# Pacing of the GpSimd u-row and v-row gathers in the slots before the dense phase

A Trainium2 kernel in raw Bass, reviewed for correctness before it was run.

## The reference

~~~python
import math
import jax, jax.numpy as jnp
from jax import lax
import numpy as np
D_MODEL = 1024
BATCH = 1
SEQ = 1024
DEPTH = 1
D_MIX = 2 * D_MODEL
GLA_HEADS = 4
GLA_DV = D_MIX // 2
GLA_DK = GLA_DV // 2
GLA_HEAD_K = GLA_DK // GLA_HEADS
GLA_HEAD_V = GLA_DV // GLA_HEADS
GLA_GATE_RANK = 16
GLA_GATE_TAU = 16.0
GLA_CHUNK = 64
SSD_DINNER = D_MIX - GLA_DV
SSD_HEADDIM = 64
SSD_HEADS = SSD_DINNER // SSD_HEADDIM
SSD_GROUPS = 2
SSD_HPG = SSD_HEADS // SSD_GROUPS
SSD_STATE = 64
SSD_CONV = 4
SSD_CHUNK = 64
SSD_CONV_DIM = SSD_DINNER + 2 * SSD_GROUPS * SSD_STATE
IN_SIZES = (GLA_DK, GLA_DK, GLA_DV, GLA_DV, GLA_GATE_RANK, SSD_DINNER, SSD_CONV_DIM, SSD_HEADS)
D_IN_PROJ = GLA_DK * 2 + GLA_DV * 2 + GLA_GATE_RANK + SSD_DINNER + SSD_CONV_DIM + SSD_HEADS
MEM_LEN = 256
MEM_HEADS = 4
MEM_HEAD_DIM = D_MODEL // MEM_HEADS
PEER_HEADS = 8
PEER_N_KEYS = 128
PEER_EXPERTS = PEER_N_KEYS * PEER_N_KEYS
PEER_KEY_DIM = 128
PEER_HALF = PEER_KEY_DIM // 2
PEER_TOPK = 16
PEER_BLOCK = 64
DEEPNORM_ALPHA = (2.0 * DEPTH) ** 0.25
DEEPNORM_BETA = (8.0 * DEPTH) ** -0.25
LN_EPS = 1e-5
RMS_EPS = 1e-6
kernel_name = 'hybrid_gla_ssd_peer_deepnorm'
def _split_points(sizes):
    pts, acc = [], 0
    for s in sizes[:-1]:
        acc += s
        pts.append(acc)
    return pts
def layer_norm(x, g, b):
    xf = x.astype(jnp.float32)
    mu = xf.mean(-1, keepdims=True)
    var = jnp.square(xf - mu).mean(-1, keepdims=True)
    return ((xf - mu) * lax.rsqrt(var + LN_EPS) * g + b).astype(x.dtype)
def rms_normalize(x):
    xf = x.astype(jnp.float32)
    return xf * lax.rsqrt(jnp.mean(jnp.square(xf), -1, keepdims=True) + RMS_EPS)
def causal_depthwise_conv(x, w, b):
    c = x.shape[-1]
    y = lax.conv_general_dilated(x, w[:, None, :], window_strides=(1,),
                                 padding=[(SSD_CONV - 1, 0)],
                                 dimension_numbers=('NWC', 'WIO', 'NWC'),
                                 feature_group_count=c)
    return y + b
def gla_chunked(q, k, v, log_a):
    bsz, s, nh, dk = q.shape
    dv = v.shape[-1]
    L = GLA_CHUNK
    nc = s // L
    def to_chunks(t):
        return t.reshape(bsz, nc, L, nh, t.shape[-1]).transpose(1, 0, 3, 2, 4)
    qc, kc, vc, gc = to_chunks(q), to_chunks(k), to_chunks(v), to_chunks(log_a)
    causal = jnp.tril(jnp.ones((L, L), dtype=bool))
    def step(state, inp):
        qi, ki, vi, gi = inp
        b = jnp.cumsum(gi.astype(jnp.float32), axis=2)
        diff = b[:, :, :, None, :] - b[:, :, None, :, :]
        decay = jnp.exp(jnp.where(causal[:, :, None], diff, -jnp.inf))
        scores = jnp.einsum('bhtd,bhsd,bhtsd->bhts', qi, ki, decay)
        o = (jnp.einsum('bhts,bhse->bhte', scores, vi)
             + jnp.einsum('bhtd,bhde->bhte', qi * jnp.exp(b), state))
        b_last = b[:, :, -1:, :]
        state = (jnp.exp(b_last[:, :, 0, :, None]) * state
                 + jnp.einsum('bhsd,bhse->bhde', ki * jnp.exp(b_last - b), vi))
        return state, o
    state0 = jnp.zeros((bsz, nh, dk, dv), jnp.float32)
    _, o = lax.scan(step, state0, (qc, kc, vc, gc))
    return o.transpose(1, 0, 3, 2, 4).reshape(bsz, s, nh, dv)
def segsum(a):
    L = a.shape[-1]
    cs = jnp.cumsum(a, -1)
    diff = cs[..., :, None] - cs[..., None, :]
    mask = jnp.tril(jnp.ones((L, L), dtype=bool))
    return jnp.where(mask, diff, -jnp.inf)
def ssd_chunked(x, dt, a_neg, bm, cm):
    bsz, s, ng, nr, p = x.shape
    n = bm.shape[-1]
    L = SSD_CHUNK
    nc = s // L
    x = x.reshape(bsz, nc, L, ng, nr, p)
    dt = dt.reshape(bsz, nc, L, ng, nr)
    bm = bm.reshape(bsz, nc, L, ng, n)
    cm = cm.reshape(bsz, nc, L, ng, n)
    a = (dt * a_neg).transpose(0, 1, 3, 4, 2)
    a_cum = jnp.cumsum(a, -1)
    lmat = jnp.exp(segsum(a))
    xdt = x * dt[..., None]
    cb = jnp.einsum('bclgn,bcsgn->bcgls', cm, bm)
    y_diag = jnp.einsum('bcgls,bcgrls,bcsgrp->bclgrp', cb, lmat, xdt)
    decay_states = jnp.exp(a_cum[..., -1:] - a_cum)
    states = jnp.einsum('bcsgn,bcgrs,bcsgrp->bcgrpn', bm, decay_states, xdt)
    chunk_decay = jnp.exp(a_cum[..., -1])
    def step(h, inp):
        st, dec = inp
        return dec[..., None, None] * h + st, h
    h0 = jnp.zeros((bsz, ng, nr, p, n), jnp.float32)
    _, h_prev = lax.scan(step, h0, (states.transpose(1, 0, 2, 3, 4, 5), chunk_decay.transpose(1, 0, 2, 3)))
    h_prev = h_prev.transpose(1, 0, 2, 3, 4, 5)
    y_off = jnp.einsum('bclgn,bcgrpn,bcgrl->bclgrp', cm, h_prev, jnp.exp(a_cum))
    return (y_diag + y_off).reshape(bsz, s, ng, nr, p)
def hybrid_mixer(h, w_in, gla_wg2, gla_bg, gla_norm_g, conv_w, conv_b, dt_bias, a_log, d_skip,
                 ssd_norm_g, w_out):
    bsz, s, _ = h.shape
    proj = h @ w_in
    q, k, v, r, g_low, z, xbc, dt_raw = jnp.split(proj, _split_points(IN_SIZES), axis=-1)
    q = q.reshape(bsz, s, GLA_HEADS, GLA_HEAD_K) * (GLA_HEAD_K ** -0.5)
    k = k.reshape(bsz, s, GLA_HEADS, GLA_HEAD_K)
    v = v.reshape(bsz, s, GLA_HEADS, GLA_HEAD_V)
    log_a = jax.nn.log_sigmoid((g_low @ gla_wg2 + gla_bg).astype(jnp.float32)) / GLA_GATE_TAU
    log_a = log_a.reshape(bsz, s, GLA_HEADS, GLA_HEAD_K)
    o = gla_chunked(q, k, v, log_a)
    o = rms_normalize(o) * gla_norm_g * jax.nn.silu(r.reshape(bsz, s, GLA_HEADS, GLA_HEAD_V).astype(jnp.float32))
    o = o.reshape(bsz, s, GLA_DV).astype(h.dtype)
    xbc = jax.nn.silu(causal_depthwise_conv(xbc, conv_w, conv_b))
    xs, bm, cm = jnp.split(xbc, [SSD_DINNER, SSD_DINNER + SSD_GROUPS * SSD_STATE], axis=-1)
    xs = xs.reshape(bsz, s, SSD_GROUPS, SSD_HPG, SSD_HEADDIM)
    bm = bm.reshape(bsz, s, SSD_GROUPS, SSD_STATE)
    cm = cm.reshape(bsz, s, SSD_GROUPS, SSD_STATE)
    dt = jax.nn.softplus((dt_raw + dt_bias).astype(jnp.float32)).reshape(bsz, s, SSD_GROUPS, SSD_HPG)
    a_neg = -jnp.exp(a_log.astype(jnp.float32)).reshape(SSD_GROUPS, SSD_HPG)
    y = ssd_chunked(xs, dt, a_neg, bm, cm) + d_skip.reshape(SSD_GROUPS, SSD_HPG)[..., None] * xs
    y = y.reshape(bsz, s, SSD_DINNER) * jax.nn.silu(z.astype(jnp.float32))
    y = rms_normalize(y.reshape(bsz, s, SSD_GROUPS, SSD_DINNER // SSD_GROUPS)).reshape(bsz, s, SSD_DINNER)
    y = (y * ssd_norm_g).astype(h.dtype)
    return jnp.concatenate([o, y], axis=-1) @ w_out
def memory_cross_attention(h, mem, wq, wk, wv, wo):
    bsz, s, _ = h.shape
    m = mem.shape[1]
    q = (h @ wq).reshape(bsz, s, MEM_HEADS, MEM_HEAD_DIM)
    k = (mem @ wk).reshape(bsz, m, MEM_HEADS, MEM_HEAD_DIM)
    v = (mem @ wv).reshape(bsz, m, MEM_HEADS, MEM_HEAD_DIM)
    scores = jnp.einsum('bshd,bmhd->bhsm', q, k).astype(jnp.float32) * (MEM_HEAD_DIM ** -0.5)
    p = jax.nn.softmax(scores, axis=-1).astype(v.dtype)
    o = jnp.einsum('bhsm,bmhd->bshd', p, v).reshape(bsz, s, MEM_HEADS * MEM_HEAD_DIM)
    return o @ wo
def peer_ffn(h, w_q, sub_keys, u, v):
    bsz, s, d = h.shape
    q = (h @ w_q).reshape(bsz, s, PEER_HEADS, 2, PEER_HALF).astype(jnp.float32)
    scores = jnp.einsum('bshpd,pkd->bshpk', q, sub_keys.astype(jnp.float32))
    s_top, i_top = lax.top_k(scores, PEER_TOPK)
    cand = (s_top[..., 0, :, None] + s_top[..., 1, None, :]).reshape(bsz, s, PEER_HEADS, PEER_TOPK * PEER_TOPK)
    best, c_idx = lax.top_k(cand, PEER_TOPK)
    i1 = jnp.take_along_axis(i_top[..., 0, :], c_idx // PEER_TOPK, axis=-1)
    i2 = jnp.take_along_axis(i_top[..., 1, :], c_idx % PEER_TOPK, axis=-1)
    expert = i1 * PEER_N_KEYS + i2
    gates = jax.nn.softmax(best, axis=-1)
    nb = s // PEER_BLOCK
    def blocks(t):
        return t.reshape(bsz, nb, PEER_BLOCK, *t.shape[2:]).swapaxes(0, 1)
    def per_block(inp):
        xb, eb, gb = inp
        act = jnp.einsum('bthkd,btd->bthk', u[eb], xb).astype(jnp.float32)
        w = (gb * jax.nn.gelu(act, approximate=False)).astype(v.dtype)
        return jnp.einsum('bthk,bthkd->btd', w, v[eb])
    out = lax.map(per_block, (blocks(h), blocks(expert), blocks(gates)))
    return out.swapaxes(0, 1).reshape(bsz, s, d)
def setup_inputs(seed: int = 0) -> dict:
    key = jax.random.key(seed)
    ks = jax.random.split(key, 32)
    f32 = jnp.float32
    def nrm(k, shape, scale):
        return jax.random.normal(k, shape, f32) * scale
    def gain(k, n):
        return 1.0 + nrm(k, (DEPTH, n), 0.02)
    dt0 = jnp.exp(jax.random.uniform(ks[7], (DEPTH, SSD_HEADS), f32, math.log(1e-3), math.log(1e-1)))
    return {
        'x': nrm(ks[0], (BATCH, SEQ, D_MODEL), 1.0),
        'mem': nrm(ks[1], (BATCH, MEM_LEN, D_MODEL), 1.0),
        'w_in': nrm(ks[2], (DEPTH, D_MODEL, D_IN_PROJ), D_MODEL ** -0.5),
        'gla_wg2': nrm(ks[3], (DEPTH, GLA_GATE_RANK, GLA_DK), GLA_GATE_RANK ** -0.5),
        'gla_bg': nrm(ks[4], (DEPTH, GLA_DK), 0.1),
        'gla_norm_g': gain(ks[5], GLA_HEAD_V),
        'ssd_conv_w': nrm(ks[6], (DEPTH, SSD_CONV, SSD_CONV_DIM), SSD_CONV ** -0.5),
        'ssd_conv_b': nrm(ks[8], (DEPTH, SSD_CONV_DIM), 0.02),
        'ssd_dt_bias': dt0 + jnp.log(-jnp.expm1(-dt0)),
        'ssd_a_log': jnp.log(jax.random.uniform(ks[9], (DEPTH, SSD_HEADS), f32, 1.0, 16.0)),
        'ssd_d': 1.0 + nrm(ks[10], (DEPTH, SSD_HEADS), 0.02),
        'ssd_norm_g': gain(ks[11], SSD_DINNER),
        'w_out': nrm(ks[12], (DEPTH, D_MIX, D_MODEL), DEEPNORM_BETA * D_MIX ** -0.5),
        'ln1_g': gain(ks[13], D_MODEL),
        'ln1_b': nrm(ks[14], (DEPTH, D_MODEL), 0.02),
        'ca_wq': nrm(ks[15], (DEPTH, D_MODEL, D_MODEL), D_MODEL ** -0.5),
        'ca_wk': nrm(ks[16], (DEPTH, D_MODEL, D_MODEL), D_MODEL ** -0.5),
        'ca_wv': nrm(ks[17], (DEPTH, D_MODEL, D_MODEL), D_MODEL ** -0.5),
        'ca_wo': nrm(ks[18], (DEPTH, D_MODEL, D_MODEL), DEEPNORM_BETA * D_MODEL ** -0.5),
        'ln2_g': gain(ks[19], D_MODEL),
        'ln2_b': nrm(ks[20], (DEPTH, D_MODEL), 0.02),
        'peer_wq': nrm(ks[21], (DEPTH, D_MODEL, PEER_HEADS * PEER_KEY_DIM), D_MODEL ** -0.5),
        'peer_keys': nrm(ks[22], (DEPTH, 2, PEER_N_KEYS, PEER_HALF), PEER_HALF ** -0.5),
        'peer_u': nrm(ks[23], (DEPTH, PEER_EXPERTS, D_MODEL), D_MODEL ** -0.5),
        'peer_v': nrm(ks[24], (DEPTH, PEER_EXPERTS, D_MODEL), DEEPNORM_BETA),
        'ln3_g': gain(ks[25], D_MODEL),
        'ln3_b': nrm(ks[26], (DEPTH, D_MODEL), 0.02),
    }
def reference(x, mem, w_in, gla_wg2, gla_bg, gla_norm_g, ssd_conv_w, ssd_conv_b, ssd_dt_bias,
              ssd_a_log, ssd_d, ssd_norm_g, w_out, ln1_g, ln1_b, ca_wq, ca_wk, ca_wv, ca_wo,
              ln2_g, ln2_b, peer_wq, peer_keys, peer_u, peer_v, ln3_g, ln3_b):
    h = x
    for l in range(DEPTH):
        mix = hybrid_mixer(h, w_in[l], gla_wg2[l], gla_bg[l], gla_norm_g[l], ssd_conv_w[l],
                           ssd_conv_b[l], ssd_dt_bias[l], ssd_a_log[l], ssd_d[l], ssd_norm_g[l], w_out[l])
        h = layer_norm(DEEPNORM_ALPHA * h + mix, ln1_g[l], ln1_b[l])
        ca = memory_cross_attention(h, mem, ca_wq[l], ca_wk[l], ca_wv[l], ca_wo[l])
        h = layer_norm(DEEPNORM_ALPHA * h + ca, ln2_g[l], ln2_b[l])
        ff = peer_ffn(h, peer_wq[l], peer_keys[l], peer_u[l], peer_v[l])
        h = layer_norm(DEEPNORM_ALPHA * h + ff, ln3_g[l], ln3_b[l])
    return h
_drawn_inputs = setup_inputs
def setup_inputs(seed=0):
    import zlib
    import numpy as np
    out = dict(_drawn_inputs(seed))
    spreads = {}
    factors = {'gla_norm_g': 3.15, 'ssd_d': 7.57, 'ln3_g': 7.871, 'ln3_b': 7.861, 'ssd_norm_g': 2.701}
    for name, (base, spread) in spreads.items():
        noise = np.random.default_rng([zlib.crc32(name.encode()), seed]).standard_normal(out[name].shape)
        drawn = base * np.exp(spread * noise) if base else spread * noise
        out[name] = __import__('jax').numpy.asarray(drawn.astype(out[name].dtype))
    for name, factor in factors.items():
        out[name] = (out[name] * factor).astype(out[name].dtype)
    return out
~~~

## The kernel before

This version passed the check below.

Parts that the change does not touch are left out, as marked.

~~~python
from contextlib import ExitStack
import math
import concourse.bass as bass
from concourse import mybir
F32 = mybir.dt.float32
F32R = mybir.dt.float32r
U32 = mybir.dt.uint32
BF16 = mybir.dt.bfloat16
ALU = mybir.AluOpType
ACT = mybir.ActivationFunctionType
AX = mybir.AxisListType.X
P = 128
SEQ = 1024
D = 1024
TILES = SEQ // P
KC = D // P
MEM = 256
HEADS_CA = 4
MEM_SCALE = (D // HEADS_CA) ** -0.5
PHEADS = 8
NKEYS = 128
TOPK = 16
PICKS = PHEADS * TOPK
LAG = TOPK + 4
U_NEAR = 5
U_RING = 8
V_NEAR = 8
V_RING = 8
V_QUADS = 2
KEYS_ROW = 2
QUAD = 32
SIDE = 4
FINAL = TOPK
ALPHA = 2.0 ** 0.25
LN_EPS = 1e-5
LEAST = -3.0e38
GLA_BLOCKS = 4
GATE_TAU = 16.0
Q_SCALE = P ** -0.5
RANK = 16
LOWS = 64
DT_ROW = 32
HEADS_SSD = 16
XBC_BLOCKS = 10
CONV = 4
KINDS = 6
LEVELS = 7
RMS_EPS = 1e-6
MIX_STEPS = 5
W_SOON = 10
BANDS = ((0, 2, 16), (2, 2, 8), (4, 4, 4), (8, 8, 2))
CELLS = sum(rows * width for _, rows, width in BANDS)
FIRST_HEADS = 3
CHUNKS = 40
GATES_CHUNK = 39
FRONT_STAGES = 58
FRONTS_AT = 20
SPAN = 45
STAGE_SLOTS = 45
CHUNK_SLOTS = 43
VALUES_AT = 1
KEEP_AT = STAGE_SLOTS + CHUNK_SLOTS + 1
STAGE_AT = {0: 0, 2: 1, 13: 10, 14: 11, 16: 13, 17: 14, 18: 15, 20: 16, 31: 25, 33: 26, 34: 27, 35: 28, 36: 29, 38: 30,
            40: 31, 51: 40, 53: 41, 54: 42, 56: 44, **{4 + q: 2 + q for q in range(8)}, **{22 + q: 17 + q for q in range(8)},
            **{42 + q: 32 + q for q in range(8)}}
GATHERED = 6
DENSE = TILES - GATHERED
DT = DENSE * P
KEPT = 6
HALF_KEYS = NKEYS // 2
TOKENS = 8
GROUPS = DT // TOKENS
GROUP_TICKS = GROUPS
HALF_TICKS = GROUP_TICKS + 2 * HALF_KEYS
SPREAD_PACE = 2
HALF_UNITS = SPREAD_PACE * GROUP_TICKS + 2 * HALF_KEYS
STREAM = 3
WEIGHED = 3
WT_STEPS = 3
NEAR_AT = 8
TAIL_STEPS = 3
def allocators(nc, ctx):
    def sb(name, shape, dt):
        return ctx.enter_context(nc.sbuf_tensor(name, shape, dt))
    def psum(name, shape, dt):
        return ctx.enter_context(nc.psum_tensor(name, shape, dt))
    def sem(name):
        return ctx.enter_context(nc.semaphore(name))
    return sb, psum, sem
ARENA = 10768
ARENA2 = 8320
ARENA3 = 4096
WIDTH = GLA_BLOCKS * P
def rounded(nc, name, shape):
    with nc.sbuf_tensor(name, shape, F32R) as twin:
# ... lines 96 to 99 left out
def shared_memory(nc, sb, sem):
    return dict(x_r=rounded(nc, "x_parts", [P, 2, KC, SEQ]), tables_r=rounded(nc, "tables_rounded", [P, 2 * KC * D]),
# ... lines 102 to 104 left out
                arena3_r=rounded(nc, "arena3_rounded", [P, ARENA3]), arena3=sb("arena3", [P, ARENA3], F32),
                far=sb("far_rows", [P, U_RING - U_NEAR + V_RING - V_NEAR, D], F32), ident=sb("ident", [P, P], F32), wv_loaded=sem("wv_loaded"), wo_loaded=sem("wo_loaded"), h1_loaded=sem("h1_loaded"))
def memory_views(shared):
    arena, arena2 = shared["arena"], shared["arena2"]
# ... lines 109 to 157 left out
def project_inputs(nc, a, scanT_dram, nat_dram, csT_dram, scalars, masks, shared):
    with ExitStack() as ctx:
# ... lines 160 to 163 left out
        PARTS = (KC * P,) * 6
# ... lines 165 to 217 left out
        NQK = 2 * GLA_BLOCKS
        NTR = NQK + XBC_BLOCKS
        taps = small_cols[:, GLA_BLOCKS:GLA_BLOCKS + CONV * XBC_BLOCKS]
        NG, PAIRS = GLA_BLOCKS, TILES // 2
        STORED = (NQK, NG)
# ... lines 223 to 605 left out
def mix_tokens(nc, a, scanT_dram, nat_dram, csT_dram, scalars, masks, h1_dram, shared, first_stage_done):
    with ExitStack() as ctx:
# ... lines 608 to 643 left out
        place = dict(X=A, L0=B, L1=C, KB=Dk, L2=A, L3=B, CB=C, OTa=B, OTb=Dk, OUT=B,
                     O=A, SN=Dk, YO=A, YD=C, HN=Dk)
# ... lines 646 to 668 left out
        GROUP_BLOCKS = D // MEM
        N_KEYS = KC // GROUP_BLOCKS
        H1_TURNED, QUERIES, SCORED, VALUED = N_KEYS, N_KEYS + 1, N_KEYS + 3, N_KEYS + 4
        CONSTS = 2 * 16
        skip = masked
        level_terms = (masked, xdt, xend, masked)
        SUMMED = GLA_BLOCKS - 1
# ... lines 676 to 1227 left out
def attend_and_retrieve(nc, a, h1_dram, h2_dram, out, shared, kept):
    with ExitStack() as ctx:
# ... lines 1230 to 1304 left out
        HALF_D = D // 2
# ... lines 1306 to 1310 left out
        GROUP_BLOCKS = D // MEM
# ... lines 1312 to 1314 left out
        VALUES_FREED = tuple(range(-1, KC - 1))
        HEADS, VALUES_TURNED, SCORES_A = 0, 2, 4
        QUERIES, KEY_SCORES, SCORES_B = 5, 6, 7
        SCORE_STEPS = (4, 7, 8, 9, 10, 11, 12, 13)
        VALUE_TABLE = 14
        FIRST_ALL = VALUE_TABLE + KC
        u_landed = [sem(f"u_landed{i}") for i in range(U_RING)]
        v_landed = [sem(f"v_landed{i}") for i in range(V_QUADS)]
        final_landed = [sem(f"final_landed{i}") for i in range(FINAL // SIDE)]
        dot_done = sem("dot_done")
        gelu_done = sem("gelu_done")
        w_ready = sem("w_ready")
        diag_ready = sem("diag_ready")
        v_used = sem("v_used")
        acc_copied = sem("acc_copied")
        h2_stored, h2_loaded, h2_near_ready = sem("h2_stored"), sem("h2_loaded"), sem("h2_near_ready")
        dense_loaded, dense_turned, dense_ready = sem("dense_h2_loaded"), sem("dense_turned"), sem("dense_ready")
        picks_ready, picks_turned, picksT_ready = sem("picks_ready"), sem("picks_turned"), sem("picksT_ready")
        hot_step, hot_ready = sem("hot_step"), sem("hot_ready")
        chosen_made, chosen_ready = sem("chosen_made"), sem("chosen_ready")
        uT_landed = [sem(f"uT_landed{i}") for i in range(STREAM)]
        vb_landed = [sem(f"vb_landed{i}") for i in range(STREAM)]
        uT_used, vb_used = sem("uT_used"), sem("vb_used")
        gelu_d_done, wT_ready = sem("gelu_d_done"), sem("wT_ready")
        vb_h_ready, vb_l_ready = sem("vb_h_ready"), sem("vb_l_ready")
        last_loaded = sem("last_h2_loaded")
        y3_ready = sem("y3_ready")
        y3_stored = sem("y3_stored")
        var3_ready, std3_ready = sem("var3_ready"), sem("std3_ready")
        h1T_made, h1T_ready = sem("h1T_made"), sem("h1T_ready")
        att_made = sem("att_made")
        negmax_ready = sem("negmax_ready")
        probs_exp = sem("probs_exp")
        probs_ready = sem("probs_ready")
        pinv_ready = sem("pinv_ready")
        probsT_made, probsT_ready = sem("probsT_made"), sem("probsT_ready")
        ca_made = sem("ca_made")
        var2_ready, std2_ready = sem("var2_ready"), sem("std2_ready")
        h2_ready = sem("h2_ready")
        h2T_made, h2T_ready = sem("h2T_made"), sem("h2T_ready")
        pq_made, pq_ready = sem("pq_made"), sem("pq_ready")
        keyscores_made, keyscores_ready = sem("keyscores_made"), sem("keyscores_ready")
        gate_logits, gate_exp = sem("gate_logits"), sem("gate_exp")
        idx_ready, idx_v_ready, gates_ready = sem("idx_ready"), sem("idx_v_ready"), sem("gates_ready")
        gates_made = sem("gates_made")
        comb_ready = sem("comb_ready")
        front_step, pick_step = sem("front_step"), sem("pick_step")
        tail_step = sem("tail_step")
        part_kept, part_step = sem("part_kept"), sem("part_step")
        SLOTS = GATHERED * PICKS
        PICKS_AT = FRONTS_AT + (TILES - 2) * SPAN + STAGE_SLOTS + CHUNK_SLOTS + 1
        FROM_SBUF = 3
        TURN_AT = PICKS_AT - CHUNK_SLOTS // 2
        DENSE_AT = PICKS_AT + 2
        DENSE_END = SLOTS - 16
        FIRST_TICK = (SPREAD_PACE * GROUP_TICKS + 3) * (DENSE_END - DENSE_AT) // (2 * HALF_UNITS)
        NEAR_END = DENSE_AT + FIRST_TICK - 4
        def tiles(body, last):
            for t in range(GATHERED):
                body(t, t % 2)
            last(GATHERED, 0)
        def near(t, n):
            slot = PICKS * t + n
            return slot < NEAR_END and n >= (NEAR_AT if t > 0 else 0) or BACK_AT <= slot < BACK_END
        def begins(f):
            return FRONTS_AT + (f - 1) * SPAN
        def stages_at(slot):
            return [(f, n) for f in range(1, TILES) for n, at in sorted(STAGE_AT.items()) if at == slot - begins(f)]
        def chunks_at(slot):
            return [(f, c) for f in range(1, TILES) for c in range(CHUNKS)
                    if c * CHUNK_SLOTS // CHUNKS == slot - begins(f) - STAGE_SLOTS]
        def keeps_at(slot):
            return [(f, slot - begins(f) - KEEP_AT) for f in range(1, GATHERED)
                    if 0 <= slot - begins(f) - KEEP_AT < SIDE * SIDE // 2]
        def tick_slot(tick):
            b, r = tick // HALF_TICKS, tick % HALF_TICKS
            units = b * HALF_UNITS + SPREAD_PACE * min(r, GROUP_TICKS) + max(r - GROUP_TICKS, 0)
            return DENSE_AT + units * (DENSE_END - DENSE_AT) // (2 * HALF_UNITS)
        BACK_AT = tick_slot(HALF_TICKS) + NEAR_AT
        BACK_END = tick_slot(HALF_TICKS + GROUP_TICKS + 3) - 4
        def ticks_at(slot):
            return [tick for tick in range(2 * HALF_TICKS) if tick_slot(tick) == slot]
        def block_tick(i, late):
            b, j = i // HALF_KEYS, i % HALF_KEYS
            return b * HALF_TICKS + GROUP_TICKS + (j if j < 2 else 2 * j - 2) + late
        def split_tick(i):
            b, j = i // HALF_KEYS, i % HALF_KEYS
            return b * HALF_TICKS + GROUP_TICKS + min(2 * j + 1, HALF_KEYS - 2 + j)
        def split_at(tick):
            return [i for i in range(NKEYS) if split_tick(i) == tick]
        def final_place(g):
            return g - (SLOTS - FINAL)
        def h2_there(engine, t):
            if t < 2:
                engine.wait_ge(h2_ready, t + 1)
            else:
                engine.wait_ge(h2_loaded, 16 * (t - 1))
        def u_row(g):
            at = g % U_RING
            return u_near[:, at, :] if at < U_NEAR else far[:, at - U_NEAR, :]
        def v_row(g):
            at = g % V_RING
            if final_place(g) >= 0:
                return final_rows[:, final_place(g), :]
            return v_near[:, at, :]
        def v_signal(g):
            return final_landed[final_place(g) // SIDE] if final_place(g) >= 0 else v_landed[g // SIDE % V_QUADS]
        def spread_row(g):
            at = g % V_RING
            if final_place(g) >= 0:
                return final_spread[:, final_place(g), :]
            return spread_near[:, at, :]
        def lagged(t, s, n):
            return (t, s, n - LAG) if n >= LAG else (t - 1, 1 - s, PICKS + n - LAG)
        with nc.Block() as block:
            @block.sync
            def _(sp):
                def next_h1(f):
                    sp.wait_ge(h2_ready, f)
                    if f >= 2:
                        if f > 2:
                            sp.wait_ge(h2_stored, 16 * (f - 2))
                        sp.wait_ge(h2T_made, f)
                    sp.dma_start(h1[:, :], h1_dram[f]).then_inc(h1_loaded, 16)
                def store_h2(f):
                    sp.wait_ge(h2_ready, f + 1)
                    sp.dma_start(h2_dram[f], pre2).then_inc(h2_stored, 16)
                def load_h2(t):
                    sp.wait_ge(h2_stored, 16 * (t - 1))
                    sp.wait_ge(y3_stored, 16 * (t - 1))
                    sp.dma_start(h2[:, t % 2, :], h2_dram[t]).then_inc(h2_loaded, 16)
                def store_y3(t, turn, source):
                    sp.wait_ge(y3_ready, turn)
                    sp.dma_start(out[t], source).then_inc(y3_stored, 16)
                def load_uT(i):
                    if i == 0:
                        sp.wait_ge(pq_made, TILES)
                    if i >= STREAM:
                        sp.wait_ge(uT_used, i - STREAM + 1)
                    sp.dma_start(uT_ring[:, i % STREAM, :, :], peer_uT[i]).then_inc(uT_landed[i % STREAM], 16)
                def load_vb(i):
                    if i >= STREAM:
                        sp.wait_ge(vb_used, i - STREAM + 1)
                    sp.dma_start(vb_ring[:, i % STREAM, :], peer_v[i * NKEYS:(i + 1) * NKEYS, :]
                                 ).then_inc(vb_landed[i % STREAM], 16)
                def load_dense_h2():
                    sp.wait_ge(h2_stored, 16 * (TILES - 2))
                    sp.wait_ge(ca_made, TILES)
                    sp.dma_start(dense_h2, h2_dram[GATHERED:TILES].rearrange("e p n -> p e n")
                                 ).then_inc(dense_loaded, 16)
                def load_last_h2():
                    sp.wait_ge(chosen_made, 2 * GROUPS)
                    sp.dma_start(last_h2, h2_dram[GATHERED:TILES].rearrange("e p n -> p e n")
                                 ).then_inc(last_loaded, 16)
                for dst, source in ((iota[:, :], a["iota"]), (norm2, a["ln"][:, 0:2, :]), (keys[:, :], a["keysT"])):
                    sp.dma_start(dst, source).then_inc(consts_loaded, 16)
                sp.dma_start(wqT, a["wqT"]).then_inc(wqT_loaded, 16)
                sp.dma_start(pwq[:, :, :], a["peer_wq"]).then_inc(pwq_loaded, 16)
                next_h1(1)
                for slot in range(SLOTS):
                    if slot == VALUES_AT + KC:
                        sp.wait_ge(first_done, FIRST_ALL)
                        sp.dma_start(ln[:, :, :], a["ln"]).then_inc(ln_loaded, 16)
                    for f, stage in stages_at(slot):
                        if stage == 38:
                            if f >= 2:
                                store_h2(f)
                            if f < TILES - 1:
                                next_h1(f + 1)
                            if f == TILES - 1:
                                load_dense_h2()
                    t, n = slot // PICKS - 1, slot % PICKS
                    if t >= 0 and n == LAG + 8:
                        store_y3(t, t + 1, h2[:, t % 2, :])
                        if t + 2 < GATHERED:
                            load_h2(t + 2)
                    if slot == begins(TILES - 1) + STAGE_SLOTS:
                        for i in range(STREAM):
                            load_uT(i)
                            load_vb(i)
                    for i in range(STREAM, NKEYS):
                        if tick_slot(block_tick(i - STREAM, 1)) == slot:
                            load_uT(i)
                        if tick_slot(block_tick(i - STREAM, 5)) == slot:
                            load_vb(i)
                    if slot == tick_slot(HALF_TICKS + GROUP_TICKS + 8):
                        load_last_h2()
                for e in range(DENSE):
                    store_y3(GATHERED + e, GATHERED + e, last_h2[:, e, :])
                store_y3(GATHERED - 1, TILES, h2[:, (GATHERED - 1) % 2, :])
                sp.wait_ge(y3_stored, 16 * TILES)
            @block.gpsimd
            def _(pool):
                def gather_u(t, s, n):
                    g = PICKS * t + n
                    if t == 0 and n in (0, FIRST_HEADS * TOPK):
                        pool.wait_ge(idx_ready, 1 if n == 0 else 2)
                    elif n == 0:
                        pool.wait_ge(idx_ready, t + 2)
                    if g == U_NEAR + KEYS_ROW:
                        pool.wait_ge(first_done, VALUE_TABLE)
                    if g >= U_RING:
                        pool.wait_ge(dot_done, g - U_RING + 1)
                    pool.indirect_dma_start(out=u_row(g), out_offset=None, in_=peer_u,
                                            in_offset=bass.IndirectOffsetOnAxis(ap=idx[:, t % KEPT, n:n + 1], axis=0)
                                            ).then_inc(u_landed[g % U_RING], 16)
                def gather_v(t, s, n):
                    g = PICKS * t + n
                    if g == 0:
                        pool.wait_ge(first_done, VALUE_TABLE)
                    if t == 0 and n in (0, FIRST_HEADS * TOPK):
                        pool.wait_ge(idx_v_ready, 1 if n == 0 else 2)
                    elif n == 0:
                        pool.wait_ge(idx_v_ready, t + 2)
                    if final_place(g) == 0:
                        pool.wait_ge(vb_used, NKEYS)
                    elif V_RING <= g < SLOTS - FINAL:
                        pool.wait_ge(v_used, (g - V_RING) // SIDE + 1)
                    pool.indirect_dma_start(out=v_row(g), out_offset=None, in_=peer_v,
                                            in_offset=bass.IndirectOffsetOnAxis(ap=idx_v[:, t % KEPT, n:n + 1], axis=0)
                                            ).then_inc(v_signal(g), 16)
                def body(t, s):
                    for n in range(PICKS):
                        gather_u(t, s, n)
                        if n >= LAG or t > 0:
                            gather_v(*lagged(t, s, n))
                def last(t, s):
                    for n in range(LAG):
                        gather_v(*lagged(t, s, n))
                tiles(body, last)
            @block.tensor
            def _(pe):
                def combine(t, s, n):
                    g = PICKS * t + n
                    if n % SIDE < SIDE - 1:
                        return
                    pe.wait_ge(diag_ready, g + 1)
                    if n == SIDE - 1 and t > 0:
                        pe.wait_ge(acc_copied, t)
                    if final_place(g) >= 0:
                        pe.wait_ge(final_landed[final_place(g) // SIDE], 16 * SIDE)
                    else:
                        pe.wait_ge(v_landed[g // SIDE % V_QUADS], 16 * SIDE * (g // SIDE // V_QUADS + 1))
                    for half in range(2):
                        for c in range(SIDE):
                            at = g - SIDE + 1 + c
                            last = pe.matmul(acc[c * QUAD:(c + 1) * QUAD, half * 512:(half + 1) * 512],
                                             spread_row(at), v_row(at)[:, half * 512:(half + 1) * 512],
                                             start=(n == SIDE - 1), stop=(n == PICKS - 1))
                    last.then_inc(v_used, 1)
                def to_T(source):
                    for k in range(KC):
                        last = pe.transpose(small[:, k * P:(k + 1) * P], source[:, k * P:(k + 1) * P], ident[:, :])
                    return last
                def front(f, s, n):
                    if n == 0:
                        pe.wait_ge(h1_loaded, 16 * (f + 1))
                        pe.wait_ge(keyscores_ready, f)
                        if f == 1:
                            pe.wait_ge(first_copied, FIRST_ALL)
                        to_T(h1).then_inc(h1T_made, 1)
                    if 4 <= n < 12:
                        q = n - 4
                        if q == 0:
                            pe.wait_ge(h1T_ready, f)
                            pe.wait_ge(keyscores_ready, f)
                        for k in range(2 * (q % 4), 2 * (q % 4) + 2):
                            c = q // 4
                            last = pe.matmul(wide[:, c * 512:(c + 1) * 512], hT[:, k, :],
                                             mem_scores_w[:, k, c * 512:(c + 1) * 512],
                                             start=(k == 0), stop=(k == KC - 1))
                        if q == 7:
                            last.then_inc(att_made, 1)
                    if n == 18:
                        if f > 0:
                            pe.wait_ge(probs_ready, f)
                        to_T(probs).then_inc(probsT_made, 1)
                    if 22 <= n < 30 and f > 0:
                        q = n - 22
                        if q == 0:
                            pe.wait_ge(probsT_ready, f + 1)
                        for k in range(2 * (q % 4), 2 * (q % 4) + 2):
                            c = q // 4
                            last = pe.matmul(wide[:, c * 512:(c + 1) * 512],
                                             hT[:, k, :],
                                             mem_values_w[:, k, c * 512:(c + 1) * 512],
                                             start=(k == 0), stop=(k == KC - 1))
                        if q == 7:
                            last.then_inc(ca_made, 1)
                    if n == 38:
                        pe.wait_ge(h2_ready, f + 1)
                        if f == 0:
                            pe.wait_ge(first_copied, SCORES_A)
                        to_T(h2[:, f, :] if f < 2 else pre2).then_inc(h2T_made, 1)
                    if 42 <= n < 50:
                        q = n - 42
                        if q == 0:
                            pe.wait_ge(h2T_ready, f + 1)
                            pe.wait_ge(pwq_loaded, 16)
                        for k in range(KC):
                            last = pe.matmul(small[:, q * P:(q + 1) * P], pwq[:, k, q * P:(q + 1) * P],
                                             hT[:, k, :], start=(k == 0), stop=(k == KC - 1))
                        if q == 7:
                            last.then_inc(pq_made, 1)
                    if 53 <= n < 55:
                        q = n - 53
                        if q == 0:
                            pe.wait_ge(pq_ready, f + 1)
                            if f == 0:
                                pe.wait_ge(consts_loaded, 49)
                        for r in range(8 * q, 8 * q + 8):
                            half, h = r // PHEADS, r % PHEADS
                            last = pe.matmul((wide, small)[half][:, h * NKEYS:(h + 1) * NKEYS],
                                             pqT[64 * half:64 * half + 64, h, :],
                                             keys[64 * half:64 * half + 64, :], start=True, stop=True)
                        if q == 1:
                            last.then_inc(keyscores_made, 1)
                def turn_dense():
                    pe.wait_ge(dense_loaded, 16)
                    pe.wait_ge(keyscores_ready, TILES)
                    for e, to in enumerate((small[:, :], wide[:, 0:D])):
                        for k in range(KC):
                            last = pe.transpose(to[:, k * P:(k + 1) * P], dense_h2[:, e, k * P:(k + 1) * P], ident[:, :])
                    last.then_inc(dense_turned, 1)
                def turn_picks():
                    pe.wait_ge(picks_ready, DENSE)
                    pe.wait_ge(dense_ready, 1)
                    for w, kind in enumerate((idx_v, gates_v, idx)):
                        for e in range(DENSE):
                            last = pe.transpose(picksT_near[:, w, e * P:(e + 1) * P],
                                                kind[:, (GATHERED + e) % KEPT, :].bitcast(F32), ident[:, :])
                    last.then_inc(picks_turned, 1)
                def choose(b, q):
                    turn = b * GROUPS + q
                    pe.wait_ge(hot_ready, turn + 1)
                    if turn < 2:
                        pe.wait_ge(dense_ready, 1)
                    elif q < 2:
                        pe.wait_ge(gelu_d_done, HALF_KEYS)
                    else:
                        pe.wait_ge(chosen_ready, turn - 1)
                    for j in range(TOKENS):
                        at = q % 2 * 512 + j * HALF_KEYS
                        last = pe.matmul(small[:, at:at + HALF_KEYS], hot2[:, q % 2, j, :], hot1[:, q % 2, j, :],
                                         start=True, stop=True)
                    last.then_inc(chosen_made, 1)
                def dense_u(i):
                    pe.wait_ge(uT_landed[i % STREAM], 16 * (i // STREAM + 1))
                    if i % HALF_KEYS < 2:
                        pe.wait_ge(chosen_ready, GROUPS * (i // HALF_KEYS + 1))
                    else:
                        pe.wait_ge(gelu_d_done, i - 1)
                    at = i % 2 * 512
                    for k in range(KC):
                        last = pe.matmul(small[:, at:at + DT], uT_ring[:, i % STREAM, k, :], dense_hT[:, k, :],
                                         start=(k == 0), stop=(k == KC - 1))
                    last.then_inc(uT_used, 1)
                def dense_v(i):
                    pe.wait_ge(vb_l_ready, i + 1)
                    pe.wait_ge(wT_ready, WT_STEPS * (i + 1))
                    if i % HALF_KEYS == 0:
                        pe.wait_ge(picksT_ready, i // HALF_KEYS + 1)
                        pe.wait_ge(dot_done, (NEAR_END, BACK_END)[i // HALF_KEYS])
                    for e in range(DENSE):
                        mine = slice(e * P, (e + 1) * P)
                        w_h, w_l = wT_h[:, i % WEIGHED, mine], wT_l[:, i % HALF_KEYS, mine]
                        for n, (w, v) in enumerate(((w_h, vb_h[:, i % 2, :]), (w_h, vb_l[:, i % STREAM, :]),
                                                    (w_l, vb_h[:, i % 2, :]))):
                            for c in range(2):
                                at = e * D + c * 512
                                last = pe.matmul(wide[:, at:at + 512], w, v[:, c * 512:(c + 1) * 512],
                                                 start=(i % HALF_KEYS == 0 and n == 0),
                                                 stop=(i % HALF_KEYS == HALF_KEYS - 1 and n == 2))
                    last.then_inc(vb_used, 1)
                def dense(tick):
                    b, r = tick // HALF_TICKS, tick % HALF_TICKS
                    if 1 <= r <= GROUP_TICKS:
                        choose(b, r - 1)
                    at, base = r - GROUP_TICKS, b * HALF_KEYS
                    if at in (0, 1):
                        dense_u(base + at)
                    elif at in (2 * HALF_KEYS - 2, 2 * HALF_KEYS - 1):
                        dense_v(base + at - HALF_KEYS)
                    elif at >= 2 and at % 2 == 0:
                        dense_u(base + at // 2 + 1)
                    elif at >= 3:
                        dense_v(base + (at - 3) // 2)
                per_head = KC // HEADS_CA
                def first_heads():
                    pe.wait_ge(probsT_ready, 1)
                    for c in range(KC):
                        h = c // per_head
                        for m in range(MEM // P):
                            last = pe.matmul(acc[:, c * P:(c + 1) * P], values[:, m, c * P:(c + 1) * P],
                                             hT[:, 2 * h + m, :], start=(m == 0), stop=(m == MEM // P - 1))
                        if c % (KC // 2) == KC // 2 - 1:
                            last.then_inc(first_done, 1)
                    pe.wait_ge(wo_loaded, 16)
                    for k in range(KC):
                        if k % (KC // 2) == 0:
                            pe.wait_ge(first_copied, k // (KC // 2) + 1)
                        for n in range(2):
                            last = pe.matmul(wide[:, n * 512:(n + 1) * 512], headsT[:, k, :], wo[:, k, n * 512:(n + 1) * 512],
                                             start=(k == 0), stop=(k == KC - 1))
                    last.then_inc(ca_made, 1)
                def turn_values(g):
                    for b in range(GROUP_BLOCKS):
                        c = g * GROUP_BLOCKS + b
                        for m in range(MEM // P):
                            at = b * MEM + m * P
                            last = pe.transpose((acc, small)[g][:, at:at + P], values[:, m, c * P:(c + 1) * P], ident[:, :])
                    last.then_inc(first_done, 1)
                def score_table(r, freed):
                    pe.wait_ge(first_copied, freed)
                    for h in range(HEADS_CA):
                        for c in range(per_head):
                            last = pe.matmul(score_place[r][:, h * MEM:(h + 1) * MEM],
                                             wqT[:, per_head * h + c, r * P:(r + 1) * P],
                                             key_rows(keys_near, keys_far, per_head * h + c),
# ... lines 1734 to 1784 left out
                def body(t, s):
                    for n in range(PICKS):
                        if n >= LAG or t > 0:
                            combine(*lagged(t, s, n))
                        slot = PICKS * t + n
# ... lines 1790 to 1799 left out
                def last(t, s):
                    for n in range(LAG):
                        combine(*lagged(t, s, n))
                tiles(body, last)
            @block.scalar
            def _(act):
# ... lines 1806 to 1957 left out
                FIRST = FIRST_HEADS * P
# ... lines 1959 to 1988 left out
                def body(t, s):
                    for n in range(PICKS):
                        if n % TOPK == 0 and n > 0:
                            gelus(t, n // TOPK - 1)
                        elif n == 0 and t > 0:
                            gelus(t - 1, PHEADS - 1)
                            if near(t, NEAR_AT):
                                bring_near(t)
                        if n >= LAG or t > 0:
                            spread(*lagged(t, s, n))
                        if n == LAG + 1 and t > 0:
                            norm3(t)
                        if t == 0 and n == 34:
# ... lines 2002 to 2023 left out
                def last(t, s):
                    gelus(t - 1, PHEADS - 1)
                    for n in range(LAG):
                        spread(*lagged(t, s, n))
                    norm3(TILES)
                tiles(body, last)
            @block.vector
            def _(dve):
                def dot(t, s, n):
                    g = PICKS * t + n
                    if n == 0 and t > 0:
                        h2_there(dve, t)
                    dve.wait_ge(u_landed[g % U_RING], 16 * (g // U_RING + 1))
                    if near(t, n) and (n == NEAR_AT or g in (0, BACK_AT)):
                        dve.wait_ge(h2_near_ready, t + 1)
# ... lines 2039 to 2122 left out
                def top_picks(f, c, hs, turn):
# ... lines 2124 to 2134 left out
                    GT = G * TOPK
# ... lines 2136 to 2324 left out
                def body(t, s):
                    for n in range(PICKS):
# ... lines 2327 to 2331 left out
                        elif n == 2 and t > 0:
                            weigh(t - 1, 1 - s, PHEADS - 1)
                        if n == LAG and t > 0:
                            norm3_a(t, h2[:, 1 - s, :], acc[:, :], v_used, PICKS // SIDE * t)
                        if n == LAG + 4 and t > 0:
                            norm3_b(t, h2[:, 1 - s, :])
                        slot = PICKS * t + n
# ... lines 2339 to 2357 left out
def program(nc, a, out):
    scanT = nc.dram_tensor("scanT_dram", (2 * GLA_BLOCKS + XBC_BLOCKS + GLA_BLOCKS, P, SEQ), F32).ap()
    nat = nc.dram_tensor("nat_dram", (3, TILES, P, D), F32).ap()
    csT = nc.dram_tensor("csT_dram", (TILES * HEADS_SSD, P), F32).ap()
    h1 = nc.dram_tensor("h1_dram", (TILES, P, D), F32).ap()
    h2 = nc.dram_tensor("h2_dram", (TILES, P, D), F32).ap()
    with ExitStack() as ctx:
        sb, psum, sem = allocators(nc, ctx)
        shared = shared_memory(nc, sb, sem)
        with ExitStack() as inner:
            scalars = inner.enter_context(nc.sbuf_tensor("scalars", [P, TILES, KINDS, HEADS_SSD], F32))
            masks = [inner.enter_context(nc.sbuf_tensor(name, shape, BF16))
# ... lines 2370 to 2373 left out
def kernel(**inputs):
# ... lines 2375 to 2400 left out
    given = {
# ... lines 2402 to 2414 left out
        "gainT": columns(np.concatenate([np.tile(x["gla_norm_g"][0], GLA_BLOCKS), x["ssd_norm_g"][0]])),
# ... lines 2416 to 2430 left out
    for name, v in given.items():
        v = np.ascontiguousarray(v)
        arrays[f"in_{name}_dram"] = v
        args[name] = nc.dram_tensor(f"in_{name}_dram", v.shape, _mybir.dt.from_np(v.dtype), kind="ExternalInput").ap()
    out = nc.dram_tensor("out_0_dram", (TILES, P, D), F32, kind="ExternalOutput").ap()
# ... lines 2436 to 2439 left out
~~~

## The change

In the slots before the dense phase, the GpSimd queue should not run far ahead with indirect gathers, so that only a few row gathers are in flight at once beside the other DMA traffic. Each u gather from slot LAG + 2 up to DENSE_AT first waits until the u row two slots earlier has landed. Each v gather in that span waits until the u row of the previous slot has landed. The existing `u_landed` semaphores serve as the pace, so no new semaphore or buffer is needed.

~~~diff
--- before.py
+++ after.py
@@ -1514,8 +1514,10 @@
                     if g == U_NEAR + KEYS_ROW:
                         pool.wait_ge(first_done, VALUE_TABLE)
                     if g >= U_RING:
                         pool.wait_ge(dot_done, g - U_RING + 1)
+                    if LAG + 2 <= g < DENSE_AT:
+                        pool.wait_ge(u_landed[(g - 2) % U_RING], 16 * ((g - 2) // U_RING + 1))
                     pool.indirect_dma_start(out=u_row(g), out_offset=None, in_=peer_u,
                                             in_offset=bass.IndirectOffsetOnAxis(ap=idx[:, t % KEPT, n:n + 1], axis=0)
                                             ).then_inc(u_landed[g % U_RING], 16)
                 def gather_v(t, s, n):
@@ -1529,8 +1531,11 @@
                     if final_place(g) == 0:
                         pool.wait_ge(vb_used, NKEYS)
                     elif V_RING <= g < SLOTS - FINAL:
                         pool.wait_ge(v_used, (g - V_RING) // SIDE + 1)
+                    if g + LAG < DENSE_AT:
+                        before = g + LAG - 1
+                        pool.wait_ge(u_landed[before % U_RING], 16 * (before // U_RING + 1))
                     pool.indirect_dma_start(out=v_row(g), out_offset=None, in_=peer_v,
                                             in_offset=bass.IndirectOffsetOnAxis(ap=idx_v[:, t % KEPT, n:n + 1], axis=0)
                                             ).then_inc(v_signal(g), 16)
                 def body(t, s):
~~~

## The check

The check is the build for the chip, then a run in the instruction-level simulator with its race detector on. The run must end, and the outputs must be finite and agree with the reference within bounds. The ways it can end:

A. it passes
B. a data race: two accesses to the same memory (SBUF, PSUM or DRAM) that nothing orders, a PSUM bank conflict among them
C. a semaphore race: a wait that different increments can meet, or an increment or clear that is not ordered with a wait and can change what the wait sees
D. deadlock or hang: instructions wait on each other for ever, whether the build finds the cycle, the simulator stops, or the run times out
E. NaN or inf turns up in an output or on the way
F. wrong values: finite, but they differ from the reference by more than the check allows
G. a read of memory that was never written or still holds another tile's data, or an access out of bounds
H. the build refuses the kernel: no space, an operand or instruction that the hardware rules do not allow, or a check of the builder such as low-precision accumulation
I. the chip stops the program with an error

## The review, before the run

The change adds only `wait_ge` calls on the GpSimd queue. No access, increment, buffer or index moves, so every ordering that held before still holds. What can break is a threshold that is never reached, a wait that an unintended increment can meet, or a closed wait cycle.

**Range.** PICKS_AT = 20 + 6·45 + 45 + 43 + 1 = 379, so DENSE_AT = 381 out of SLOTS = 768. DENSE_AT is assigned before `nc.Block()`, so the closure sees a plain integer. The u waits cover g = 22..380. The v waits cover g = 0..360.

**u threshold.** `pool.wait_ge(u_landed[(g - 2) % U_RING], 16 * ((g - 2) // U_RING + 1))` names gather g-2. The ring is 8 and each gather adds 16 to its own slot's semaphore.
- For g = 22 the target is gather 20, slot 4, threshold 48. Gathers 4, 12 and 20 give exactly 48.
- For g = 380 the target is gather 378, slot 2, threshold 16·48 = 768. Slot 2 has received 48 gathers by then.

**v threshold.** `lagged` returns global slot G - LAG when the body is at slot G. For t > 0 this is 128(t-1) + 128 + n - 20 = 128t + n - 20. So `before = g + LAG - 1` is G-1, and gather_u(G-1) was issued in the previous trip.
- For g = 0, `before` is 19, slot 3, threshold 48, met by gathers 3, 11 and 19.
- For g = 360, `before` is 379, slot 3, threshold 768, met by 48 gathers.
- In `last`, g + LAG ≥ 768, so no wait is added there.

**Deadlock.** Each new wait names a DMA that the same queue issued earlier. Such a DMA needs nothing later from GpSimd to finish. The old `pool.wait_ge(dot_done, g - U_RING + 1)` already relied on this: GpSimd stands there until the vector engine has used gather g-8, which must first land. The landing of an already issued u row depends on no v row, so putting it ahead of a v gather closes no cycle through `v_used` or `diag_ready`. Consumers may start later, but nothing waits for GpSimd to be early.

**Semaphore ambiguity.** While GpSimd waits for gather g-2, the next increment of that slot would come from gather g+6, which is later in the same queue. For the v wait it is gather G+7, also later. Two gathers on one slot cannot be in flight together, because gather g needs dot g-8 done, and that dot waited for the landing of g-8. So only the named gather can complete the count. The full multiple of 16 is used, which the Trainium skill's DMA page (DMA: Bandwidth & Descriptors) requires before data counts as landed.

**Second waiter.** The vector engine waits on the same semaphore with `16 * (g // U_RING + 1)`. `wait_ge` consumes nothing and no clear is visible, so two waiters do not disturb each other.

**Buffers.** u ring reuse is still guarded by `dot_done`, v ring reuse by `v_used`, and the final rows by `vb_used`. The first v gather and the first u gather into far row `KEYS_ROW` are still guarded by `first_done`. None of these was removed or reordered.

**Build.** GpSimd gains about 720 waits. A gather can now follow three waits, as in gather_u at slot 48. The sync engine's `next_h1` already puts three before a DMA and `dense_v` has up to four before a matmul, so this form is accepted. The thresholds stay below the 1536 that the vector engine already waits for.

**Numerics, shapes, uninitialised reads.** Nothing here is touched.

**Least trusted place.** The slower gathers shift the timing between the dots, the combines and the front stages in PSUM. Only an ordering that held by luck could be exposed. The visible joins, such as `pe.wait_ge(dot_done, (NEAR_END, BACK_END)[i // HALF_KEYS])` and `acc_copied`, are semaphores and not timing. Part of the scalar and vector code is not shown, so a small chance remains.

Chances: A 95%, B 1.5%, C 1%, D 1%, E 0.2%, F 0.5%, G 0.3%, H 0.3%, I 0.2%.

Forecast: A.

## The result

The version passed the check. It also gave the right result on a Trainium2 chip.

## An earlier try

An earlier version of this change failed with a semaphore race:

~~~text
SemaphoreRace: Pool (I-5900) waits for semaphore $243 v_landed0 >= 16, which can be met by Pool (I-5888) (incremented it to 16) and also by Pool (I-5896) (incremented it to 32): on hardware the wait may pass after either.
~~~

From that version to this one:

~~~diff
--- before.py
+++ after.py
@@ -1510,21 +1510,19 @@
                     if t == 0 and n in (0, FIRST_HEADS * TOPK):
                         pool.wait_ge(idx_ready, 1 if n == 0 else 2)
                     elif n == 0:
                         pool.wait_ge(idx_ready, t + 2)
                     if g == U_NEAR + KEYS_ROW:
                         pool.wait_ge(first_done, VALUE_TABLE)
                     if g >= U_RING:
                         pool.wait_ge(dot_done, g - U_RING + 1)
                     if LAG + 2 <= g < DENSE_AT:
-                        before = g - LAG - 2
-                        pool.wait_ge(v_landed[before // SIDE % V_QUADS],
-                                     16 * (SIDE * (before // SIDE // V_QUADS) + before % SIDE + 1))
+                        pool.wait_ge(u_landed[(g - 2) % U_RING], 16 * ((g - 2) // U_RING + 1))
                     pool.indirect_dma_start(out=u_row(g), out_offset=None, in_=peer_u,
                                             in_offset=bass.IndirectOffsetOnAxis(ap=idx[:, t % KEPT, n:n + 1], axis=0)
                                             ).then_inc(u_landed[g % U_RING], 16)
                 def gather_v(t, s, n):
                     g = PICKS * t + n
                     if g == 0:
                         pool.wait_ge(first_done, VALUE_TABLE)
                     if t == 0 and n in (0, FIRST_HEADS * TOPK):
                         pool.wait_ge(idx_v_ready, 1 if n == 0 else 2)
~~~

## Which parts matter

Each of these was run through the same check:

- the change without its part at lines 1518 to 1518 (from `pool.indirect_dma_start(out=u_row(g), out_offset=None, in_=peer_u,`) of the kernel before: passed the check
- the change without its part at lines 1533 to 1533 (from `pool.indirect_dma_start(out=v_row(g), out_offset=None, in_=peer_v,`) of the kernel before: passed the check

## Why

The change adds only waits on the GpSimd queue. The main ways it can fail are a count that is never reached, a count that the wrong gather can meet, or a closed cycle of waits.

**Which increment meets the u wait.** `pool.wait_ge(u_landed[(g - 2) % U_RING], 16 * ((g - 2) // U_RING + 1))` names gather g-2.
- The gather before it on that semaphore is g-10. It has already landed, because gather g-2 stood behind `pool.wait_ge(dot_done, g - U_RING + 1)`, and the dot of g-10 itself waits for `16 * (g // U_RING + 1)`.
- The gather after it on that semaphore is g+6, which GpSimd issues later than the wait.
- So one DMA at most is in flight on each `u_landed` semaphore, and the count has one possible cause. At g = 22 it is 48, from gathers 4, 12 and 20.

**Which increment meets the v wait.** `before = g + LAG - 1` is the u gather of the previous trip. In trip G the body calls `gather_u(t, s, n)` for G and then `gather_v(*lagged(t, s, n))` for G-20, so gather G-1 is already issued. The next gather on its semaphore is G+7, which is later.

**The earlier try decides this point.** It paced the u gathers on `v_landed[before // SIDE % V_QUADS]` with `before = g - LAG - 2`.
- Four v gathers of a quad share one such semaphore. The count 16 on `v_landed[0]` arises only for `before` = 0, that is g = 22.
- By then the trips for slots 20 and 21 have issued v gathers 0 and 1, both on that semaphore, and nothing orders their landings.
- The tool's message says the same: the wait for `v_landed0 >= 16` "can be met by Pool (I-5888) (incremented it to 16) and also by Pool (I-5896) (incremented it to 32)".
- `combine` uses these semaphores safely because it asks only for whole quads, `16 * SIDE * (g // SIDE // V_QUADS + 1)`. A next quad on the same semaphore is held back by `v_used`.
- The Trainium skill's page "DMA: Bandwidth & Descriptors" gives the general rule: two DMAs in flight on one semaphore can fill the count for each other, so each in-flight slot should have its own.

**Deadlock.** In code order, the awaited u gather comes two trips before the waiting u gather, or one trip before the waiting v gather, on the same queue. It has already passed its own `dot_done` wait, so its landing needs no later instruction in the GpSimd queue. A slip to `before = g + LAG + 1` would make GpSimd wait for a gather that it issues only in the next trip, and it would stop there for ever (not run).

**Range.** DENSE_AT is 381. The u waits cover g = 22 to 380 and the v waits g = 0 to 360. The largest target is gather 379, well inside the 768 gathers, and the 20 v gathers in `last` get no new wait.

**Buffers.** Reuse of the u ring still rests on `dot_done`, of the v ring on `v_used`, and of the final rows on `vb_used`. No guard was removed. Both runs with one part left out also passed, so neither wait depends on the other, and neither is needed for the result.

**Not settled.** No run shows whether the pacing changes the kernel's time. The `dot_done` increments stand in lines not printed, so the count of one per dot is read from the waits and from the pass.

## On a chip

The simulator's pass leaves open how the gathers' landings interleave on hardware, where DMAs are not ordered by queue, as the skill page on DMA states. This version also gave the right result on a Trainium2 chip; whether the pacing alters speed rests on nothing shown.

## The review in hindsight

The review was right, and one step decided it: "Two gathers on one slot cannot be in flight together, because gather g needs dot g-8 done, and that dot waited for the landing of g-8." That is exactly the property the earlier try lacked when it counted single v gathers on a semaphore shared by a quad, and that try failed with the semaphore race this step rules out. The review also checked that each awaited gather precedes its waiter on the same queue, with the end values of both ranges worked out.

It did not set `u_landed` against `v_landed`. The contrast of one DMA in flight per semaphore with up to four would have shown why the choice of semaphore matters here.

## What to carry to other kernels

When a wait is added on an existing DMA semaphore, list every DMA that may be in flight on that semaphore at that point. Check that no DMA other than those the count is meant to cover can help to reach it; a partial count on a semaphore shared by several unordered DMAs in flight is a semaphore race, as the earlier try showed. Then check that the awaited DMA, where the waiter's own queue issues it, comes before the wait, and that it needs nothing that comes after the wait.
